# A change to a kernel

A Trainium2 kernel in Tile for eight cores. Each change is traced through the code before it is run; then its result is given, and at the end why.

## The inputs

From the reference program:

~~~python
D_MODEL = 1024
BATCH = 1
SEQ = 256
DEPTH = 2
N_SELF = DEPTH // 2
N_CROSS = DEPTH - N_SELF
N_DENSE = (DEPTH + 1) // 2
N_MOE = DEPTH // 2
CONV_WIDTH = 3
N_HEADS = 16
HEAD_DIM = D_MODEL // N_HEADS
BLOCK_Q = 128
D_FF = 2816
D_FF_EXPERT = 2816
N_EXPERTS = 8
TOP_K = 2
RMS_EPS = 1e-6
kernel_name = "yoco_shortconv_stickbreaking_moe"
_drawn_inputs = setup_float32
def setup_float32(seed: int = 0) -> dict:
    key = jax.random.key(0)
    ks = jax.random.split(key, 16)
    f32 = jnp.float32
    d = D_MODEL
    def nrm(k, shape, fan_in):
        return jax.random.normal(k, shape, f32) * (fan_in ** -0.5)
    def gain(k, shape):
        return 1.0 + 0.02 * jax.random.normal(k, shape, f32)
    return {
        "x": jax.random.normal(ks[0], (BATCH, SEQ, d), f32),
        "g_mix": gain(ks[1], (DEPTH, d)),
        "g_ffn": gain(ks[2], (DEPTH, d)),
        "g_final": gain(ks[3], (d,)),
        "a_w_in": nrm(ks[4], (N_SELF, d, 3 * d), d),
        "a_conv_w": nrm(ks[5], (N_SELF, CONV_WIDTH, d), CONV_WIDTH),
        "a_w_out": nrm(ks[6], (N_SELF, d, d), d),
        "g_kv": gain(ks[7], (d,)),
        "w_kv": nrm(ks[8], (d, 2 * d), d),
        "b_w_q": nrm(ks[9], (N_CROSS, d, d), d),
        "b_w_o": nrm(ks[10], (N_CROSS, d, d), d),
        "ffn_w_gu": nrm(ks[11], (N_DENSE, d, 2 * D_FF), d),
        "ffn_w_down": nrm(ks[12], (N_DENSE, D_FF, d), D_FF),
        "moe_w_router": nrm(ks[13], (N_MOE, d, N_EXPERTS), d),
        "moe_w_gu": nrm(ks[14], (N_MOE, N_EXPERTS, d, 2 * D_FF_EXPERT), d),
        "moe_w_down": nrm(ks[15], (N_MOE, N_EXPERTS, D_FF_EXPERT, d), D_FF_EXPERT),
    }
def setup_float32(seed=0):
    import zlib
    import numpy as np
    out = dict(_drawn_inputs(seed))
    spreads = {}
    factors = {}
    for name, (base, spread) in spreads.items():
        noise = np.random.default_rng([zlib.crc32(name.encode()), seed]).standard_normal(out[name].shape)
        drawn = base * np.exp(spread * noise) if base else spread * noise
        out[name] = __import__('jax').numpy.asarray(drawn.astype(out[name].dtype))
    for name, factor in factors.items():
        out[name] = (out[name] * factor).astype(out[name].dtype)
    return out
def setup_inputs():
    return {k: jnp.asarray(v).astype(jnp.bfloat16) for k, v in setup_float32(0).items()}
~~~

## The kernel

This version passes the check below. Lines that stand in the diff are not repeated here, as marked.

~~~python
import numpy as np
import concourse.bass as bass
from concourse import mybir
F32 = mybir.dt.float32
BF = mybir.dt.bfloat16
U32 = mybir.dt.uint32
AF = mybir.ActivationFunctionType
ALU = mybir.AluOpType
AX = mybir.AxisListType
# ... lines 10 to 17 stand in the diff
        "a_w_out": (None, None, CORES),
        "a_conv_w": (None, None, CORES),
        "b_w_q": (None, None, CORES),
        "b_w_o": (None, None, CORES),
        "ffn_w_down": (None, CORES, None),
        "moe_w_router": (None, CORES, None),
        "moe_w_gu": (None, CORES, None, None),
        "moe_w_down": (None, CORES, None, None),
        "g_ffn": (None, CORES),
    }
# ... lines 28 to 33 stand in the diff
        for e in range(9):
            selp[r * 9 + e, e] = 1.0
        selp[r * 9 + 8, 9:] = 1.0
    seld = nc.inline_tensor(selp, "selp")
    eid = nc.inline_tensor(
        np.repeat(np.arange(8, dtype=np.float32)[:, None], 128, 1)[:, :, None].copy(), "eid"
    )
    with (
        tc.sbuf_pool(name="w", bufs=1) as wp,
        tc.sbuf_pool(name="a", bufs=1) as ap,
        tc.sbuf_pool(name="rot", bufs=2) as rp,
# ... lines 45 to 51 stand in the diff
            return pq.tile([128, 512], F32, name=name, tag="aux", bufs=2)
        stream = []
        def wload(dst, src):
            d = nc.sync.dma_start(out=dst, in_=src)
            if len(stream) >= DEPTH:
                tc.add_manual_dep(d.ins, stream[-DEPTH].ins.name, sync_dep, reason="pace")
            stream.append(d)
# ... lines 59 to 84 stand in the diff
        for kk in range(2):
            wload(wout[:, kk * 4 : kk * 4 + 4, :], osrc[:, kk * 4 : kk * 4 + 4, :])
        wfg = wp.tile([128, 8, 2, 352], BF, name="wfg")
        fsrc = ins["ffn_w_gu"][0].rearrange("(k p) (t c) -> p k t c", p=128, t=2)
        for t in range(2):
            for kk in range(4):
                ks = slice(kk * 2, kk * 2 + 2)
                wload(wfg[:, ks, t, :], fsrc[:, ks, t, bass.ds(pid * 352, 352)])
        wfd = wp.tile([128, 3, 1024], BF, name="wfd")
        for kk in range(3):
            n = 96 if kk == 2 else 128
            wload(wfd[0:n, kk, :], ins["ffn_w_down"][0][kk * 128 : kk * 128 + n])
        wkv = wp.tile([128, 8, 2, 128], BF, name="wkv")
        ksrc = ins["w_kv"].rearrange("(k p) (t c) -> p k t c", p=128, t=2)
        wq = wp.tile([128, 8, 128], BF, name="wq")
        qsrc = ins["b_w_q"][0].rearrange("(k p) c -> p k c", p=128)
        wo = wp.tile([128, 8, 128], BF, name="wo")
        wosrc = ins["b_w_o"][0].rearrange("(k p) c -> p k c", p=128)
        for t in range(2):
            for kk in range(2):
                ks = slice(kk * 4, kk * 4 + 4)
                wload(wkv[:, ks, t, :], ksrc[:, ks, t, bass.ds(pid * 128, 128)])
        for w, s in ((wq, qsrc), (wo, wosrc)):
            for kk in range(2):
                ks = slice(kk * 4, kk * 4 + 4)
                wload(w[:, ks, :], s[:, ks, :])
        wr = ap.tile([128, 8], BF, name="wr")
        nc.scalar.dma_start(out=wr[:], in_=ins["moe_w_router"][0])
        gfb = ap.tile([128, 1024], BF, name="gfb")
        wload(gfb[:], ins["g_final"].rearrange("(o d) -> o d", o=1).broadcast_to([128, 1024]))
        gf1 = ap.tile([128, 128], BF, name="gf1")
        wload(gf1[:], ins["g_ffn"][1:2, :].broadcast_to([128, 128]))
        ecol = ap.tile([128, 1], F32, name="ecol")
        nc.sync.dma_start(out=ecol[:], in_=eid[bass.ds(pid, 1)].rearrange("o p f -> (o p) f"))
        sel = ap.tile([72, 137], F32, name="sel")
        nc.scalar.dma_start(out=sel[:], in_=seld[:, :])
        sel_l = sel[:, 0:9]
        sel_b = sel[:, 9:137]
        mgu = wp.tile([128, 8, 5632], BF, name="mgu")
        msrc = ins["moe_w_gu"][0, 0].rearrange("(k p) c -> p k c", p=128)
        for c in range(11):
            for t in range(2):
                c0 = t * 2816 + c * 256
                for kk in range(2):
# ... lines 129 to 142 stand in the diff
            nc.gpsimd.affine_select(
                out=t[:], in_=t[:], compare_op=op, fill=fill, base=base, pattern=[[step, 128]], channel_multiplier=cm
            )
            return t
        identb = tri("identb", BF, 0.0, 1.0, 0, 1, -1, ALU.is_equal)
# ... lines 148 to 155 stand in the diff
        nc.vector.memset(eps[:], 1e-6)
# ... lines 157 to 192 stand in the diff
            for k in range(8):
                nc.tensor.matmul(p[:, 0:256], win[:, k, t, :], hT[:, k, :], start=(k == 0), stop=(k == 7))
            pin.append(p)
            if t == 0:
                psb = aux("psb")
# ... lines 198 to 221 stand in the diff
            if stat is not None:
                st = rp.tile([72, 256], F32, name="strecv", tag="strecv")[0 : 8 * rows, :]
                bufs.append(st)
            with tc.collective(replica_groups=G, shared_outs=bufs, sems=len(bufs)) as cc:
                kw = dict(rearrange="R p S f -> S p R f") if a2a else dict(repeat="R p f -> S p R f")
# ... lines 227 to 232 stand in the diff
        def stat_row(name, xT):
            sq = ap.tile([128, 256], BF, name="sq", tag="sq")
            nc.scalar.activation(sq[:], xT, AF.Square)
            p = aux("pst")
            nc.tensor.matmul(p[0:1, 0:256], onesb[:, 0:1], sq[:], start=True, stop=True)
            st = ap.tile([9, 256], F32, name=name, tag="st", bufs=2)[0:1, :]
            nc.scalar.copy(st, p[0:1, 0:256])
            return st
        def bcast_rstd(name, lhsT, st):
            p = aux("pbc")
            nc.tensor.matmul(p[:, 0:256], lhsT, st, start=True, stop=True)
            rb = ap.tile([128, 256], F32, name=name, tag="rb", bufs=2)
            rstd_of(rb[:], p[:, 0:256])
            return rb
# ... lines 247 to 268 stand in the diff
            w = c1 - c0
            pg = psum("pg")
            for k in range(8):
                nc.tensor.matmul(pg[:w, 0:256], wfg[:, k, 0, c0:c1], h1[:, k, :], start=(k == 0), stop=(k == 7))
# ... lines 273 to 278 stand in the diff
            nc.vector.tensor_mul(g1[:w, :], pg[:w, 0:256], rb1[:w, :])
            nc.scalar.activation(sg[:w, :], g1[:w, :], AF.Silu)
            nc.vector.tensor_mul(u1[:w, :], pu[:w, 0:256], rb1[:w, :])
            nc.vector.tensor_mul(aT[:w, m, :], sg[:w, :], u1[:w, :])
        dpart = ap.tile([128, 8, 256], BF, name="dpart", tag="b4")
        for m2 in range(4):
            p = psum("pd")
            for i in range(2):
                m = m2 * 2 + i
                for k in range(3):
                    w = 96 if k == 2 else 128
                    nc.tensor.matmul(
                        p[:, i * 256 : (i + 1) * 256],
                        wfd[:w, k, m * 128 : (m + 1) * 128],
                        aT[:w, k, :],
                        start=(k == 0),
                        stop=(k == 2),
                    )
            dst = dpart[:, 2 * m2 : 2 * m2 + 2, :].rearrange("p a b -> p (a b)")
            if m2 % 2 == 0:
# ... lines 299 to 320 stand in the diff
            nc.tensor.transpose(ptt[:, j * 128 : (j + 1) * 128], x2T[:, j * 128 : (j + 1) * 128], identf[:])
        nc.vector.tensor_copy(x2t[:], ptt[:, 0:256])
        pk = psum("pk")
        for k in range(8):
            nc.tensor.matmul(pk[:, 0:256], wkv[:, k, 0, :], h2[:, k, :], start=(k == 0), stop=(k == 7))
        pqr = psum("pqr")
        for k in range(8):
            nc.tensor.matmul(pqr[:, 0:256], wq[:, k, :], h2[:, k, :], start=(k == 0), stop=(k == 7))
        rb2 = bcast_rstd("rb2", onesf[0:8, :], s2)
        ptk = aux("ptk")
        for j in range(2):
            nc.tensor.matmul(
                ptk[:, j : j + 1], s2[:, j * 128 : (j + 1) * 128], onesf[0:8, 0:1], start=True, stop=True
            )
        rt2 = ap.tile([128, 2], F32, name="rt2")
        rstd_of(rt2[:], ptk[:, 0:2])
        kT = ap.tile([128, 256], BF, name="kT")
        qT = ap.tile([128, 256], BF, name="qT")
        vv = ap.tile([128, 2, 128], BF, name="vv")
        nc.vector.tensor_mul(kT[:], pk[:, 0:256], rb2[:])
        nc.vector.scalar_tensor_tensor(qT[:], pqr[:, 0:256], 0.125, rb2[:], ALU.mult, ALU.mult)
        za, zb = [], []
        for h in range(2):
            sl = slice(h * 64, h * 64 + 64)
            z0 = psum("z0")
            z1 = psum("z1")
            nc.tensor.matmul(z0[:, 0:256], kT[sl, 0:128], qT[sl, :], start=True, stop=False)
            nc.tensor.matmul(z0[:, 0:128], identb[:], mask[:], start=False, stop=True)
            nc.tensor.matmul(z1[:, 0:128], kT[sl, 128:256], qT[sl, 128:256], start=True, stop=False)
            nc.tensor.matmul(z1[:, 0:128], identb[:], mask[:], start=False, stop=True)
            za.append(z0)
            zb.append(z1)
        pv = psum("pv")
        for j in range(2):
            for k in range(8):
                nc.tensor.matmul(
                    pv[:, j * 128 : (j + 1) * 128],
                    h2[:, k, j * 128 : (j + 1) * 128],
                    wkv[:, k, 1, :],
                    start=(k == 0),
                    stop=(k == 7),
                )
        sps = []
        for h in range(2):
            ab = ap.tile([128, 384], F32, name="ab", tag="ab", bufs=2)
            nc.scalar.activation(ab[:, 0:256], za[h][:, 0:256], AF.Abs)
            nc.scalar.activation(ab[:, 256:384], zb[h][:, 0:128], AF.Abs)
            nc.scalar.activation(ab[:], ab[:], AF.Exp, scale=-1.0)
            nc.scalar.activation(ab[:], ab[:], AF.Ln, bias=1.0)
            sp = ap.tile([128, 384], BF, name="sp", tag="sp", bufs=2)
            nc.vector.scalar_tensor_tensor(sp[:, 0:256], za[h][:, 0:256], 0.0, ab[:, 0:256], ALU.max, ALU.add)
            nc.vector.scalar_tensor_tensor(sp[:, 256:384], zb[h][:, 0:128], 0.0, ab[:, 256:384], ALU.max, ALU.add)
            sps.append(sp)
# ... lines 374 to 380 stand in the diff
            nc.tensor.matmul(
                za[h][:, 0:256], ntri[:], sp[:, 0:256], start=False, stop=True, skip_group_check=True
            )
            nc.tensor.matmul(
                za[h][:, 128:256], nones[:], sp[:, 256:384], start=False, stop=True, skip_group_check=True
            )
            nc.tensor.matmul(
                zb[h][:, 0:128], ntri[:], sp[:, 256:384], start=False, stop=True, skip_group_check=True
            )
            at = ap.tile([128, 384], BF, name="at", tag="at", bufs=2)
            nc.scalar.activation(at[:, 0:256], za[h][:, 0:256], AF.Exp)
            nc.scalar.activation(at[:, 256:384], zb[h][:, 0:128], AF.Exp)
            nc.tensor.matmul(po[sl, 0:256], vv[:, 0, sl], at[:, 0:256], start=True, stop=False)
            nc.tensor.matmul(po[sl, 128:256], vv[:, 1, sl], at[:, 256:384], start=False, stop=True)
        nc.vector.tensor_copy(omine[:], po[:, 0:256])
        oall, _ = exchange(omine[:])
        wl = ap.tile([128, 9], F32, name="wl")
        nc.vector.memset(wl[:], 0.0)
        nc.vector.tensor_copy(wl[:, 0:8], wr[:])
        on9 = ap.tile([128, 9], BF, name="on9")
        nc.vector.memset(on9[:], 0.0)
        nc.vector.memset(on9[:, 8:9], 1.0)
        p = psum("pwo")
        for k in range(8):
            nc.tensor.matmul(p[:, 0:256], wo[:, k, :], oall[:, k, :], start=(k == 0), stop=(k == 7))
        pt = psum("pwt")
        for j in range(2):
            for k in range(8):
                nc.tensor.matmul(
                    pt[:, j * 128 : (j + 1) * 128],
                    oall[:, k, j * 128 : (j + 1) * 128],
                    wo[:, k, :],
                    start=(k == 0),
                    stop=(k == 7),
                )
        x3T = ap.tile([128, 256], F32, name="x3T", tag="sg", bufs=2)
        nc.vector.tensor_add(x3T[:], p[:, 0:256], x2T[:])
# ... lines 418 to 427 stand in the diff
            gf1[:].unsqueeze(1).broadcast_to([128, 2, 128]),
            ALU.mult,
        )
        pl = aux("pl")
        nc.tensor.matmul(pl[0:9, 0:256], wl[:], x3f[:], start=True, stop=False)
        nc.tensor.matmul(pl[0:9, 0:256], on9[:], sq3[:], start=False, stop=True)
        st3 = ap.tile([9, 256], F32, name="st3", tag="st", bufs=2)
        nc.scalar.copy(st3[:], pl[0:9, 0:256])
        h3, s3 = exchange(x3g[:].rearrange("p j d -> p (j d)"), st3[:], 9)
        lg = ap.tile([128, 2, 9], F32, name="lg")
        pr = aux("pr")
        for j in range(2):
            nc.tensor.matmul(
                pr[:, j * 16 : j * 16 + 9], s3[:, j * 128 : (j + 1) * 128], sel_l, start=True, stop=True
            )
        nc.vector.tensor_copy(lg[:], pr[:, 0:32].rearrange("p (j e) -> p j e", j=2)[:, :, 0:9])
        rt3 = ap.tile([128, 2], F32, name="rt3")
        rstd_of(rt3[:], lg[:, :, 8])
        m8 = ap.tile([128, 2, 8], F32, name="m8")
        i8 = ap.tile([128, 2, 8], U32, name="i8")
        f8 = ap.tile([128, 2, 2], F32, name="f8")
        for j in range(2):
            nc.vector.max(m8[:, j, :], lg[:, j, 0:8])
            nc.vector.max_index(i8[:, j, :], m8[:, j, :], lg[:, j, 0:8])
        nc.vector.tensor_copy(f8[:], i8[:, :, 0:2])
        eq = ap.tile([128, 2, 2], F32, name="eq")
        nc.vector.tensor_scalar(eq[:], f8[:], ecol[:], None, ALU.is_equal)
        sel2 = ap.tile([128, 2], F32, name="sel2")
        nc.vector.tensor_add(sel2[:], eq[:, :, 0], eq[:, :, 1])
# ... lines 457 to 470 stand in the diff
            )
        dd = ap.tile([128, 2], F32, name="dd")
        nc.vector.tensor_sub(dd[:], m8[:, :, 1], m8[:, :, 0])
# ... lines 474 to 480 stand in the diff
        w2 = ap.tile([128, 2], F32, name="w2")
        nc.vector.tensor_mul(w2[:], ex[:], w1[:])
        gate = ap.tile([128, 2], F32, name="gate")
# ... lines 484 to 512 stand in the diff
            for i in range(2):
# ... lines 514 to 554 stand in the diff
        yr, _ = exchange(yp[:].rearrange("p s j d -> p s (j d)"), a2a=True)
        p = psum("px4")
        for k in range(8):
            nc.tensor.matmul(p[:, 0:256], identb[:], yr[:, k, :], start=(k == 0), stop=(k == 7))
        x4 = ap.tile([128, 256], F32, name="x4", tag="u1", bufs=2)
        nc.vector.tensor_add(x4[:], p[:, 0:256], x3t[:])
        pay = ap.tile([128, 130], F32, name="pay")
        nc.vector.tensor_copy(pay[:, 0:128].bitcast(BF), x4[:])
        for j in range(2):
            sqj = ap.tile([128, 128], F32, name="sqj", tag="sqj", bufs=2)
            nc.scalar.activation(
                sqj[:], x4[:, j * 128 : (j + 1) * 128], AF.Square, accum_out=pay[:, 128 + j : 129 + j]
            )
        fin, _ = exchange(pay[:], shape=(8, 130), dt=F32)
        sf = ap.tile([128, 2], F32, name="sf")
# ... lines 570 to 576 stand in the diff
                ot,
                fin[:, :, j * 64 : (j + 1) * 64].bitcast(BF),
                rf[:, j : j + 1],
                gfb[:].rearrange("p (r d) -> p r d", r=8),
                ALU.mult,
                ALU.mult,
            )
            nc.sync.dma_start(out=out[0, j * 128 : (j + 1) * 128, :], in_=ot.rearrange("p r d -> p (r d)"))
~~~

## The check

Each version is built for the chip and then run in the instruction-level simulator with its race detector on. The run must end, and the outputs must be finite and agree with the reference within bounds. A version can fail by a data race, a semaphore race, a deadlock, NaN or inf, wrong values, a read of memory that it has not written, or a refusal by the build. The simulator fills memory that was never written with NaN and refuses most reads of bytes that still belong to an earlier tile. Tile gives a tile its slot at its first write; tiles of one tag take their slots in the order in which the code first writes them, while other ready work may be reordered; a deadlock over slots is found when the kernel is built. The race detector takes semaphore waits and drains, with what follows from them, as order. Queue order serves between TensorE's matmuls and transposes, except in the row-tile case below; on another engine it does not order a compute instruction's write after an earlier compute instruction's read, whatever the distance. It also counts as data races, when nothing orders them, two engines on one PSUM bank and 32-partition quadrant, reads included; two matmuls from different row tiles of one tiling mode into one bank and quadrant; and two Pool instructions in which different Q7 cores both read or both write the same 16 partitions, the cores being counted from each operand's start partition. A wait on an engine's compute instruction covers its earlier compute instructions. Most reads of SBUF or PSUM bytes last written under another tensor's name are refused, padding included.

## Change 1, to the kernel above

~~~diff
--- before.py
+++ after.py
@@ -10,8 +10,7 @@
 CORES = ("core_a", "core_b", "hbm")
 G = [list(range(8))]
 NEG = -1.0e30
-CAP = 96
-DEPTH = 5
+DEPTH = 3
 LNEXP = "natural_log_exp_and_others"
 def input_shard_spec():
     return {
@@ -28,6 +27,7 @@
 def kernel(tc, ins, outs):
     nc = tc.nc
     out = outs[0]
+    nosync = mybir.DependencyInfo(mybir.DependencyClass.NoSync, mybir.DependencyReason.DATA)
     sync_dep = mybir.DependencyInfo(mybir.DependencyClass.Sync, mybir.DependencyReason.DATA)
     selp = np.zeros((72, 137), np.float32)
     for r in range(8):
@@ -45,7 +45,10 @@
         tc.psum_pool(name="ps", bufs=5) as pp,
         tc.psum_pool(name="ps2", bufs=1) as pq,
     ):
+        def table(name):
+            tc.keep_in_program_order(nc.scalar.preload_act_table_set(name))
         pid = nc.sync.partition_id()
+        pid_a = nc.scalar.partition_id()
         def psum(name):
             return pp.tile([128, 512], F32, name=name, tag="mm")
         def aux(name):
@@ -59,26 +62,35 @@
             return d
         x = ins["x"][0]
         xt = ap.tile([128, 2, 1024], BF, name="xt", tag="xt")
-        for j in range(2):
-            nc.sync.dma_start(out=xt[:, j, :], in_=x[j * 128 : (j + 1) * 128, :])
-        gst = ap.tile([32, 128], BF, name="gst")
-        nc.vector.memset(gst[:], 0.0)
-        nc.scalar.dma_start(out=gst[0:8, :], in_=ins["g_mix"][0].rearrange("(k p) -> k p", p=128))
-        nc.scalar.dma_start(out=gst[8:16, :], in_=ins["g_kv"].rearrange("(k p) -> k p", p=128))
-        nc.scalar.dma_start(out=gst[16:24, :], in_=ins["g_mix"][1].rearrange("(k p) -> k p", p=128))
-        nc.scalar.dma_start(out=gst[24:27, :], in_=ins["a_conv_w"][0])
-        nc.scalar.dma_start(out=gst[27:29, :], in_=ins["g_ffn"][:, :])
-        nc.scalar.preload_act_table_set(LNEXP)
+        nc.sync.dma_start(out=xt[:, 0, :], in_=x[0:128, :])
+        nc.scalar.dma_start(out=xt[:, 1, :], in_=x[128:256, :])
+        gst = ap.tile([24, 128], BF, name="gst")
+        nc.scalar.dma_start(out=gst[0:16, :], in_=ins["g_mix"].rearrange("l (k p) -> (l k) p", p=128))
+        nc.scalar.dma_start(out=gst[16:24, :], in_=ins["g_kv"].rearrange("(k p) -> k p", p=128))
+        table(LNEXP)
+        onesb = ap.tile([128, 128], BF, name="onesb")
+        nc.vector.memset(onesb[:], 1.0)
+        ones512 = onesb[:].unsqueeze(1).broadcast_to([128, 4, 128])
+        def warm(n):
+            d = pq.tile([128, 512], F32, name="warm", tag="warm")
+            for _ in range(n):
+                tc.keep_in_program_order(
+                    nc.tensor.matmul(d[:].rearrange("p (a b) -> p a b", a=4), onesb[:], ones512, start=True, stop=True)
+                )
+        warm(9)
         win = wp.tile([128, 8, 3, 128], BF, name="win")
         wsrc = ins["a_w_in"][0].rearrange("(k p) (t c) -> p k t c", p=128, t=3)
         for t in range(3):
             for kk in range(2):
                 ks = slice(kk * 4, kk * 4 + 4)
                 wload(win[:, ks, t, :], wsrc[:, ks, t, bass.ds(pid * 128, 128)])
+        gst2 = ap.tile([5, 128], BF, name="gst2")
+        nc.scalar.dma_start(out=gst2[0:3, :], in_=ins["a_conv_w"][0])
+        nc.scalar.dma_start(out=gst2[3:5, :], in_=ins["g_ffn"][:, :])
         xs = ap.tile([128, 2, 128], BF, name="xs")
-        nc.sync.dma_start(
+        nc.scalar.dma_start(
             out=xs[:],
-            in_=x.rearrange("(j p) d -> p j d", p=128)[:, :, bass.ds(pid * 128, 128)],
+            in_=x.rearrange("(j p) d -> p j d", p=128)[:, :, bass.ds(pid_a * 128, 128)],
         )
         wout = wp.tile([128, 8, 128], BF, name="wout")
         osrc = ins["a_w_out"][0].rearrange("(k p) c -> p k c", p=128)
@@ -129,14 +141,29 @@
                     ks = slice(kk * 4, kk * 4 + 4)
                     wload(mgu[:, ks, c0 : c0 + 256], msrc[:, ks, c0 : c0 + 256])
         dsrc = ins["moe_w_down"][0, 0].rearrange("(k p) c -> p k c", p=128)
-        mdn = [None] * 22
-        k0 = 0
-        for tag, n in (("md0", 4), ("md1", 4), ("md2", 3), ("wout", 1), ("win", 3), ("wfd", 3), ("wkv", 2), ("wq", 1), ("wo", 1)):
-            t = wp.tile([128, n, 1024], BF, name="mdn_" + tag, tag=tag)
-            for i in range(n):
-                wload(t[:, i, :], dsrc[:, k0 + i, :])
-                mdn[k0 + i] = t[:, i, :]
-            k0 += n
+        mdn = {}
+        for g, parts in enumerate(
+            ((("md0", 22),), (("md1", 22),), (("win", 12), ("wout", 4), ("wfd", 6)), (("wfd", 6), ("wkv", 8), ("wq", 4), ("wo", 4)))
+        ):
+            k0 = 0
+            for tag, n in parts:
+                if (g, tag) == (3, "wfd"):
+                    off = 6
+                else:
+                    off = 0
+                    t = wp.tile([128, 12 if tag == "wfd" else n, 256], BF, name="mdn_" + tag, tag=tag)
+                    if tag == "wfd":
+                        tfd = t
+                if tag == "wfd":
+                    t = tfd
+                i = 0
+                while i < n:
+                    m = min(n - i, 6 if n % 4 else 4)
+                    wload(t[:, off + i : off + i + m, :], dsrc[:, k0 + i : k0 + i + m, g * 256 : (g + 1) * 256])
+                    i += m
+                for i in range(n):
+                    mdn[g, k0 + i] = t[:, off + i, :]
+                k0 += n
         def tri(name, dt, fill, keep, base, cm, step, op):
             t = ap.tile([128, 128], dt, name=name)
             nc.gpsimd.memset(t[:], keep)
@@ -148,8 +175,6 @@
         identf = tri("identf", F32, 0.0, 1.0, 0, 1, -1, ALU.is_equal)
         onesf = ap.tile([128, 128], F32, name="onesf")
         nc.vector.memset(onesf[:], 1.0)
-        onesb = ap.tile([128, 128], BF, name="onesb")
-        nc.vector.memset(onesb[:], 1.0)
         nones = ap.tile([128, 128], BF, name="nones")
         nc.vector.memset(nones[:], -1.0)
         eps = ap.tile([128, 1], F32, name="eps")
@@ -157,36 +182,41 @@
         ntri = tri("ntri", BF, 0.0, -1.0, 0, 1, -1, ALU.is_ge)
         mask = tri("mask", BF, 0.0, NEG, 0, 1, -1, ALU.is_ge)
         utri = tri("utri", BF, 0.0, 1.0, 0, -1, 1, ALU.is_gt)
-        iot = ap.tile([128, CAP], F32, name="iot")
-        nc.gpsimd.iota(iot[:], pattern=[[1, CAP]], base=0, channel_multiplier=0, allow_small_or_imprecise_dtypes=True)
+        iot = ap.tile([128, 256], BF, name="iot")
+        nc.gpsimd.iota(iot[:], pattern=[[1, 256]], base=0, channel_multiplier=0, allow_small_or_imprecise_dtypes=True)
         def rstd_of(dst, ssq):
             n = dst.shape[0]
             nc.scalar.activation(dst, ssq, AF.Ln, scale=1.0 / 1024, bias=eps[:n, :])
             nc.scalar.activation(dst, dst, AF.Exp, scale=-0.5)
-        gps = pq.tile([128, 1024], BF, name="gps", tag="aux", bufs=2)
-        nc.tensor.transpose(gps[:, 0:32], gst[:], identb[0:32, 0:32])
-        gv = ap.tile([128, 32], F32, name="gv")
-        nc.vector.tensor_copy(gv[:], gps[:, 0:32])
         ssq0 = ap.tile([128, 2], F32, name="ssq0")
         junk = ap.tile([128, 1024], BF, name="junk", tag="ys")
         hT = ap.tile([128, 8, 256], BF, name="hT", tag="b4")
+        tps = []
         for j in range(2):
             tp = pp.tile([128, 8, 128], BF, name="tp", tag="mm")
             for k in range(8):
                 nc.tensor.transpose(tp[:, k, :], xt[:, j, k * 128 : (k + 1) * 128], identb[:])
-            js = slice(j * 128, (j + 1) * 128)
-            nc.vector.tensor_tensor(
-                hT[:, 0:5, js], tp[:, 0:5, :], gv[:, 0:5].unsqueeze(2).broadcast_to([128, 5, 128]), ALU.mult
-            )
-            for k in range(5, 8):
-                nc.scalar.mul(hT[:, k, js], tp[:, k, :], gv[:, k : k + 1])
+            tps.append(tp)
+        gps = pq.tile([128, 1024], BF, name="gps", tag="aux", bufs=2)
+        nc.tensor.transpose(gps[:, 0:24], gst[:], identb[0:24, 0:24])
+        gv = ap.tile([128, 24], F32, name="gv")
+        nc.vector.tensor_copy(gv[:], gps[:, 0:24])
+        for kh in range(2):
+            ks = slice(kh * 4, kh * 4 + 4)
+            for j in range(2):
+                nc.vector.tensor_tensor(
+                    hT[:, ks, j * 128 : (j + 1) * 128],
+                    tps[j][:, ks, :],
+                    gv[:, ks].unsqueeze(2).broadcast_to([128, 4, 128]),
+                    ALU.mult,
+                )
         for j in range(2):
             nc.scalar.activation(junk[:], xt[:, j, :], AF.Square, accum_out=ssq0[:, j : j + 1])
         rs0 = ap.tile([128, 2], F32, name="rs0")
         rstd_of(rs0[:], ssq0[:])
         dg = ap.tile([128, 2, 128], F32, name="dg", tag="dg")
         for j in range(2):
-            nc.gpsimd.tensor_scalar_mul(dg[:, j, :], identf[:], rs0[:, j : j + 1])
+            nc.scalar.mul(dg[:, j, :], identf[:], rs0[:, j : j + 1])
         pin = []
         for t in range(3):
             p = psum("pin")
@@ -198,24 +228,28 @@
                 nc.tensor.matmul(
                     psb[:, 0:256], onesf[:], dg[:].rearrange("p j t -> p (j t)"), start=True, stop=True
                 )
+                gps2 = pq.tile([128, 1024], BF, name="gps2", tag="aux", bufs=2)
+                nc.tensor.transpose(gps2[:, 0:5], gst2[:], identb[0:5, 0:5])
+                gv2 = ap.tile([128, 5], F32, name="gv2")
+                nc.scalar.copy(gv2[:], gps2[:, 0:5])
+        rbq = ap.tile([128, 256], F32, name="rbq", tag="g1", bufs=2)
+        nc.scalar.activation(rbq[:], psb[:, 0:256], AF.Square)
         rb0 = ap.tile([128, 256], F32, name="rb0", tag="rb", bufs=2)
         nc.scalar.copy(rb0[:], psb[:, 0:256])
-        rbq = ap.tile([128, 256], F32, name="rbq", tag="g1", bufs=2)
-        nc.gpsimd.tensor_mul(rbq[:], rb0[:], rb0[:])
         t1 = ap.tile([128, 256], F32, name="t1", tag="g1", bufs=2)
         u = ap.tile([128, 258], F32, name="u")
         nc.vector.memset(u[:, 0:2], 0.0)
         nc.vector.tensor_mul(t1[:], pin[0][:, 0:256], rbq[:])
         nc.vector.tensor_mul(u[:, 2:258], pin[1][:, 0:256], t1[:])
         cv = ap.tile([128, 256], F32, name="cv", tag="u1", bufs=2)
-        nc.vector.tensor_scalar_mul(cv[:], u[:, 2:258], gv[:, 26:27])
-        nc.vector.scalar_tensor_tensor(cv[:], u[:, 1:257], gv[:, 25:26], cv[:], ALU.mult, ALU.add)
-        nc.vector.scalar_tensor_tensor(cv[:], u[:, 0:256], gv[:, 24:25], cv[:], ALU.mult, ALU.add)
+        nc.vector.tensor_scalar_mul(cv[:], u[:, 2:258], gv2[:, 2:3])
+        nc.vector.scalar_tensor_tensor(cv[:], u[:, 1:257], gv2[:, 1:2], cv[:], ALU.mult, ALU.add)
+        nc.vector.scalar_tensor_tensor(cv[:], u[:, 0:256], gv2[:, 0:1], cv[:], ALU.mult, ALU.add)
         t3 = ap.tile([128, 256], F32, name="t3", tag="sg", bufs=2)
         nc.vector.tensor_mul(t3[:], pin[2][:, 0:256], rb0[:])
-        ym = ap.tile([128, 256], BF, name="ym")
+        ym = ap.tile([128, 256], BF, name="ym", tag="mine", bufs=2)
         nc.vector.tensor_mul(ym[:], cv[:], t3[:])
-        def exchange(mine, stat=None, rows=0, a2a=False, shape=(8, 256), dt=BF):
+        def exchange(mine, stat=None, rows=0, a2a=False, shape=(8, 256), dt=BF, nwarm=8):
             dst = rp.tile([128, *shape], dt, name="recv", tag="recv")
             bufs = [dst[:]]
             st = None
@@ -227,6 +261,7 @@
                 cc.remote_dma_broadcast_einops(dst[:], mine, remote_sem=cc.sems[0], **kw)
                 if stat is not None:
                     cc.remote_dma_broadcast_einops(st, stat, remote_sem=cc.sems[1], repeat="R p f -> S (R p) f")
+                warm(nwarm)
                 for s, b in zip(cc.sems, bufs):
                     cc.wait_inc(s, 16, acquire=[b])
             return dst, st
@@ -247,22 +282,20 @@
         yall, _ = exchange(ym[:])
         xres = ap.tile([128, 256], F32, name="xres", tag="xres")
         xg = ap.tile([128, 256], F32, name="xg", tag="xg")
-        tps = pq.tile([128, 1024], BF, name="tps", tag="aux", bufs=2)
-        for j in range(2):
-            nc.tensor.transpose(tps[:, j * 128 : (j + 1) * 128], xs[:, j, :], identb[:])
-        nc.scalar.copy(xres[:], tps[:, 0:256])
-        nc.scalar.mul(xg[:], tps[:, 0:256], gv[:, 27:28])
+        txs = pq.tile([128, 1024], BF, name="txs", tag="aux", bufs=2)
+        for j in range(2):
+            nc.tensor.transpose(txs[:, j * 128 : (j + 1) * 128], xs[:, j, :], identb[:])
+        nc.scalar.copy(xres[:], txs[:, 0:256])
+        nc.scalar.mul(xg[:], txs[:, 0:256], gv2[:, 3:4])
         p = psum("po")
         for k in range(8):
             nc.tensor.matmul(p[:, 0:256], wout[:, k, :], yall[:, k, :], start=(k == 0), stop=(k == 7))
-        x1g = ap.tile([128, 256], BF, name="x1g")
-        nc.vector.scalar_tensor_tensor(x1g[:], p[:, 0:256], gv[:, 27:28], xg[:], ALU.mult, ALU.add)
+        x1g = ap.tile([128, 256], BF, name="x1g", tag="mine", bufs=2)
+        nc.vector.scalar_tensor_tensor(x1g[:], p[:, 0:256], gv2[:, 3:4], xg[:], ALU.mult, ALU.add)
         x1T = ap.tile([128, 256], F32, name="x1T", tag="xT", bufs=2)
         nc.vector.tensor_add(x1T[:], p[:, 0:256], xres[:])
         st1 = stat_row("st1", x1T[:])
         h1, s1 = exchange(x1g[:], st1, 1)
-        rb1 = bcast_rstd("rb1", onesf[0:8, :], s1)
-        nc.scalar.preload_act_table_set("silu_and_others")
         aT = ap.tile([128, 3, 256], BF, name="aT", tag="aT")
         for m in range(3):
             c0, c1 = m * 128, min(352, m * 128 + 128)
@@ -273,6 +306,9 @@
             pu = psum("pu")
             for k in range(8):
                 nc.tensor.matmul(pu[:w, 0:256], wfg[:, k, 1, c0:c1], h1[:, k, :], start=(k == 0), stop=(k == 7))
+            if m == 0:
+                rb1 = bcast_rstd("rb1", onesf[0:8, :], s1)
+                table("silu_and_others")
             g1 = ap.tile([128, 256], F32, name="g1", tag="g1", bufs=2)
             sg = ap.tile([128, 256], F32, name="sg", tag="sg", bufs=2)
             u1 = ap.tile([128, 256], F32, name="u1", tag="u1", bufs=2)
@@ -299,22 +335,22 @@
                 nc.vector.tensor_copy(dst, p[:])
             else:
                 nc.scalar.copy(dst, p[:])
-        nc.scalar.preload_act_table_set(LNEXP)
+        table(LNEXP)
         dall, _ = exchange(dpart[:], a2a=True)
         p = psum("px2")
         for k in range(8):
             nc.tensor.matmul(p[:, 0:256], identb[:], dall[:, k, :], start=(k == 0), stop=(k == 7))
-        x2b = ap.tile([128, 256], BF, name="x2b")
+        x2b = ap.tile([128, 256], BF, name="x2b", tag="mine", bufs=2)
         nc.vector.tensor_add(x2b[:], p[:, 0:256], x1T[:])
         x2T = ap.tile([128, 256], F32, name="x2T", tag="xT", bufs=2)
         nc.vector.tensor_add(x2T[:], p[:, 0:256], x1T[:])
         st2 = stat_row("st2", x2T[:])
         for k in range(8):
-            nc.vector.tensor_scalar_mul(wkv[:, k], wkv[:, k], gv[:, 8 + k : 9 + k])
-            nc.vector.tensor_scalar_mul(wq[:, k], wq[:, k], gv[:, 16 + k : 17 + k])
+            nc.vector.tensor_scalar_mul(wkv[:, k], wkv[:, k], gv[:, 16 + k : 17 + k])
+            nc.vector.tensor_scalar_mul(wq[:, k], wq[:, k], gv[:, 8 + k : 9 + k])
         h2, s2 = exchange(x2b[:], st2, 1)
         x2g = ap.tile([128, 256], F32, name="x2g", tag="xg")
-        nc.vector.tensor_scalar_mul(x2g[:], x2T[:], gv[:, 28:29])
+        nc.vector.tensor_scalar_mul(x2g[:], x2T[:], gv2[:, 4:5])
         x2t = ap.tile([128, 256], F32, name="x2t", tag="xres")
         ptt = aux("ptt")
         for j in range(2):
@@ -374,7 +410,7 @@
         for j in range(2):
             nc.vector.tensor_scalar_mul(vv[:, j, :], pv[:, j * 128 : (j + 1) * 128], rt2[:, j : j + 1])
         po = aux("poh")
-        omine = ap.tile([128, 256], BF, name="omine")
+        omine = ap.tile([128, 256], BF, name="omine", tag="mine", bufs=2)
         for h in range(2):
             sl = slice(h * 64, h * 64 + 64)
             sp = sps[h]
@@ -418,10 +454,10 @@
         sq3 = ap.tile([128, 256], BF, name="sq3", tag="sq")
         nc.scalar.activation(sq3[:], x3T[:], AF.Square)
         x3f = ap.tile([128, 256], F32, name="x3f", tag="g1", bufs=2)
-        nc.vector.scalar_tensor_tensor(x3f[:], p[:, 0:256], gv[:, 28:29], x2g[:], ALU.mult, ALU.add)
+        nc.vector.scalar_tensor_tensor(x3f[:], p[:, 0:256], gv2[:, 4:5], x2g[:], ALU.mult, ALU.add)
         x3t = ap.tile([128, 256], F32, name="x3t")
         nc.vector.tensor_add(x3t[:], pt[:, 0:256], x2t[:])
-        x3g = ap.tile([128, 2, 128], BF, name="x3g")
+        x3g = ap.tile([128, 2, 128], BF, name="x3g", tag="mine", bufs=2)
         nc.vector.tensor_tensor(
             x3g[:],
             x3t[:].rearrange("p (j d) -> p j d", j=2),
@@ -457,14 +493,41 @@
         selb = ap.tile([128, 2], BF, name="selb")
         nc.vector.tensor_copy(selb[:], sel2[:])
         ppos = aux("ppos")
+        nc.tensor.matmul(ppos[:, 2:3], onesb[:], selb[:, 0:1], start=True, stop=False)
+        nc.tensor.matmul(ppos[:, 2:3], onesb[:], selb[:, 1:2], start=False, stop=True)
         nc.tensor.matmul(ppos[:, 0:1], utri[:], selb[:, 0:1], start=True, stop=True)
         nc.tensor.matmul(ppos[:, 1:2], utri[:], selb[:, 1:2], start=True, stop=False)
         nc.tensor.matmul(ppos[:, 1:2], onesb[:], selb[:, 0:1], start=False, stop=True)
+        cnt = ap.tile([1, 2], F32, name="cnt")
+        nc.vector.tensor_scalar(cnt[:, 0:1], ppos[0:1, 2:3], 64.0, None, ALU.max)
+        nc.vector.tensor_scalar(cnt[:, 1:2], ppos[0:1, 2:3], 128.5, 511.0, ALU.is_gt, ALU.mult)
+        nc.vector.tensor_scalar_add(cnt[:, 1:2], cnt[:, 1:2], 1.0)
+        cnti = ap.tile([1, 2], mybir.dt.int32, name="cnti")
+        nc.vector.tensor_copy(cnti[:], cnt[:])
+        n_pe = nc.tensor.value_load(cnti[0:1, 0:1], min_val=64, max_val=256)
+        o_pe = nc.tensor.value_load(cnti[0:1, 1:2], min_val=1, max_val=512)
+        n_dv = nc.vector.value_load(cnti[0:1, 0:1], min_val=64, max_val=256)
+        sr = [nc.tensor.shape_register(i) for i in range(2)]
+        ms = [nc.tensor.move_shape([sr[0]], [[(1, n_pe)]]), nc.tensor.move_shape([sr[1]], [[(1, o_pe)]])]
+        n_ac = nc.scalar.value_load(cnti[0:1, 0:1], min_val=64, max_val=256)
+        srd = [nc.vector.shape_register(i) for i in range(2)]
+        msd = nc.vector.move_shape(srd, [[(1, n_dv)], [(1, n_dv), (256, 2)]])
+        sra = nc.scalar.shape_register(0)
+        msa = nc.scalar.move_shape([sra], [[(1, n_ac), (256, 2)]])
+        def dcopy(i, out, in_):
+            d = nc.vector.tensor_copy(out.shape_from_register(srd[i]), in_.shape_from_register(srd[i]))
+            tc.add_manual_dep(d.ins, msd.ins.name, nosync, reason="shape")
+        def dact(out, in_, func):
+            d = nc.scalar.activation(out.shape_from_register(sra), in_.shape_from_register(sra), func)
+            tc.add_manual_dep(d.ins, msa.ins.name, nosync, reason="shape")
+        def dmm(i, out, lhsT, rhs, **kw):
+            d = nc.tensor.matmul(out.shape_from_register(sr[i]), lhsT, rhs.shape_from_register(sr[i]), **kw)
+            tc.add_manual_dep(d.ins, ms[i].ins.name, nosync, reason="shape")
         pen = ap.tile([128, 2], F32, name="pen")
         nc.vector.tensor_scalar(pen[:], sel2[:], -4096.0, 4096.0, ALU.mult, ALU.add)
         pos = ap.tile([128, 2], F32, name="pos")
         nc.vector.tensor_add(pos[:], ppos[:, 0:2], pen[:])
-        Pm = ap.tile([128, 2, CAP], BF, name="Pm")
+        Pm = ap.tile([128, 2, 256], BF, name="Pm", tag="ab", bufs=2)
         for j in range(2):
             nc.vector.tensor_scalar(
                 Pm[:, j, :], iot[:], pos[:, j : j + 1], rt3[:, j : j + 1], ALU.is_equal, ALU.mult
@@ -474,7 +537,7 @@
         nc.vector.tensor_mul(dd[:], dd[:], rt3[:])
         ex = ap.tile([128, 2], F32, name="ex")
         nc.scalar.activation(ex[:], dd[:], AF.Exp)
-        nc.scalar.preload_act_table_set("silu_and_others")
+        table("silu_and_others")
         w1 = ap.tile([128, 2], F32, name="w1")
         nc.vector.tensor_scalar_add(w1[:], ex[:], 1.0)
         nc.vector.reciprocal(w1[:], w1[:])
@@ -484,29 +547,36 @@
         nc.vector.tensor_mul(gate[:], eq[:, :, 0], w1[:])
         nc.vector.tensor_mul(w2[:], eq[:, :, 1], w2[:])
         nc.vector.tensor_add(gate[:], gate[:], w2[:])
-        hs = ap.tile([128, 8, CAP], BF, name="hs", tag="aT")
-        for r2 in range(2):
+        hs = ap.tile([128, 8, 256], BF, name="hs", tag="xt")
+        for r2 in range(4):
             pgt = psum("pgt")
-            for r in range(4):
+            for r in range(2):
                 for j in range(2):
-                    nc.tensor.matmul(
-                        pgt[:, r * CAP : (r + 1) * CAP],
-                        h3[:, r2 * 4 + r, j * 128 : (j + 1) * 128],
+                    dmm(
+                        0,
+                        pgt[:, r * 256 : (r + 1) * 256],
+                        h3[:, r2 * 2 + r, j * 128 : (j + 1) * 128],
                         Pm[:, j, :],
                         start=(j == 0),
                         stop=(j == 1),
                     )
-            dst = hs[:, r2 * 4 : r2 * 4 + 4, :].rearrange("p a b -> p (a b)")
-            if r2 == 0:
-                nc.vector.tensor_copy(dst, pgt[:, 0 : 4 * CAP])
+            dst = hs[:, r2 * 2 : r2 * 2 + 2, :].rearrange("p a b -> p (a b)")
+            if r2 % 2 == 0:
+                dcopy(1, dst, pgt[:])
             else:
-                nc.scalar.copy(dst, pgt[:, 0 : 4 * CAP])
-        PG = ap.tile([128, 2, CAP], BF, name="PG")
+                dact(dst, pgt[:], AF.Copy)
+        PG = ap.tile([128, 2, 256], BF, name="PG", tag="ab", bufs=2)
         for j in range(2):
             nc.vector.tensor_scalar(
                 PG[:, j, :], iot[:], pos[:, j : j + 1], gate[:, j : j + 1], ALU.is_equal, ALU.mult
             )
-        ea = ap.tile([128, 22, CAP], BF, name="ea")
+        ea = wp.tile([128, 22, 256], BF, name="ea", tag="wfg")
+        sgs, ups = [], []
+        for i in range(2):
+            sgs.append(ap.tile([128, 512], BF, name="sgm", tag="sg", bufs=2))
+            ups.append(ap.tile([128, 512], BF, name="upm", tag="g1", bufs=2))
+            nc.gpsimd.memset(sgs[i][:], 0.0)
+            nc.gpsimd.memset(ups[i][:], 0.0)
         for mm in range(0, 22, 2):
             pg = psum("pg")
             pu = psum("pu")
@@ -514,41 +584,80 @@
                 m = mm + i
                 for p, o in ((pg, 0), (pu, 2816)):
                     for k in range(8):
-                        nc.tensor.matmul(
-                            p[:, i * CAP : (i + 1) * CAP],
+                        dmm(
+                            0,
+                            p[:, i * 256 : (i + 1) * 256],
                             mgu[:, k, o + m * 128 : o + (m + 1) * 128],
                             hs[:, k, :],
                             start=(k == 0),
                             stop=(k == 7),
                         )
-            sg = ap.tile([128, 256], F32, name="sg", tag="sg", bufs=2)
-            nc.scalar.activation(sg[:, 0 : 2 * CAP], pg[:, 0 : 2 * CAP], AF.Silu)
-            nc.vector.tensor_mul(
-                ea[:, mm : mm + 2, :].rearrange("p a b -> p (a b)"), pu[:, 0 : 2 * CAP], sg[:, 0 : 2 * CAP]
-            )
+            sg, up = sgs[mm // 2 % 2], ups[mm // 2 % 2]
+            dact(sg[:], pg[:], AF.Silu)
+            dcopy(1, up[:], pu[:])
+            nc.vector.tensor_mul(ea[:, mm : mm + 2, :].rearrange("p a b -> p (a b)"), up[:], sg[:])
         pgT = pq.tile([128, 1024], BF, name="pgT", tag="aux", bufs=2)
-        for j in range(2):
-            nc.tensor.transpose(pgT[:CAP, j * 128 : (j + 1) * 128], PG[:, j, :], identb[:])
-        PGT = ap.tile([CAP, 2, 128], BF, name="PGT")
-        nc.vector.tensor_copy(PGT[:].rearrange("p a b -> p (a b)"), pgT[:CAP, 0:256])
-        py = [psum("py0"), psum("py1")]
-        for k in range(22):
-            for n in range(2):
+        for h in range(2):
+            for j in range(2):
+                nc.tensor.transpose(
+                    pgT[:, h * 256 + j * 128 : h * 256 + (j + 1) * 128], PG[:, j, h * 128 : (h + 1) * 128], identb[:]
+                )
+        PGT = ap.tile([128, 2, 256], BF, name="PGT")
+        nc.vector.tensor_copy(PGT[:].rearrange("p a b -> p (a b)"), pgT[:, 0:512])
+        table(LNEXP)
+        yT = ap.tile([128, 8, 256], BF, name="yT", tag="b4")
+        nc.gpsimd.memset(yT[:], 0.0)
+        py = {}
+        def down(db, k0, k1):
+            if k0 == 0:
+                py[db] = psum("py")
+            for k in range(k0, k1):
+                dmm(
+                    0,
+                    py[db][:, 0:256],
+                    mdn[db // 2, k][:, (db % 2) * 128 : (db % 2) * 128 + 128],
+                    ea[:, k, :],
+                    start=(k == 0),
+                    stop=(k == 21),
+                )
+            if k1 == 22:
+                dcopy(0, yT[:, db, :], py[db][:, 0:256])
+        ys = ap.tile([128, 2, 1024], BF, name="ys", tag="ys")
+        def turn(n):
+            tp = pq.tile([128, 2, 4, 128], BF, name="tpy", tag="aux", bufs=2)
+            for i in range(4):
+                for h in range(2):
+                    nc.tensor.transpose(tp[:, h, i, :], yT[:, n * 4 + i, h * 128 : (h + 1) * 128], identb[:])
+            nc.vector.tensor_copy(ys[:, 0, n * 512 : n * 512 + 512], tp[:, 0].rearrange("p a b -> p (a b)"))
+            nc.scalar.copy(ys[:, 1, n * 512 : n * 512 + 512], tp[:, 1].rearrange("p a b -> p (a b)"))
+        for db in range(3):
+            down(db, 0, 20)
+        for db in range(3):
+            down(db, 20, 22)
+        for db in range(3, 6):
+            down(db, 0, 22)
+        turn(0)
+        for db in range(6, 8):
+            down(db, 0, 22)
+        turn(1)
+        yp = ap.tile([128, 8, 2, 128], BF, name="yp", tag="xt")
+        for n in range(2):
+            for j in range(2):
+                p = psum("pc")
                 nc.tensor.matmul(
-                    py[n][:CAP, :], ea[:, k, :], mdn[k][:, n * 512 : (n + 1) * 512], start=(k == 0), stop=(k == 21)
-                )
-        nc.scalar.preload_act_table_set(LNEXP)
-        ys = ap.tile([CAP, 2, 512], BF, name="ys", tag="ys")
-        nc.vector.tensor_copy(ys[:, 0, :], py[0][:CAP, :])
-        nc.scalar.copy(ys[:, 1, :], py[1][:CAP, :])
-        yp = ap.tile([128, 8, 2, 128], BF, name="yp", tag="b4")
-        for j in range(2):
-            for n in range(2):
-                p = psum("pc")
-                nc.tensor.matmul(p[:], PGT[:, j, :], ys[:, n, :], start=True, stop=True)
+                    p[:], PGT[:, 0, j * 128 : (j + 1) * 128], ys[:, 0, n * 512 : n * 512 + 512], start=True, stop=False
+                )
+                dmm(
+                    1,
+                    p[:],
+                    PGT[:, 1, j * 128 : (j + 1) * 128],
+                    ys[:, 1, n * 512 : n * 512 + 512],
+                    start=False,
+                    stop=True,
+                )
                 dst = yp[:, n * 4 : n * 4 + 4, j, :]
                 src = p[:].rearrange("p (a b) -> p a b", a=4)
-                if n == 0:
+                if j == 0:
                     nc.vector.tensor_copy(dst, src)
                 else:
                     nc.scalar.copy(dst, src)
@@ -570,7 +679,7 @@
         nc.vector.tensor_reduce(sf[:], fin[:, :, 128:130].rearrange("p r j -> p j r"), AX.X, ALU.add)
         rf = ap.tile([128, 2], F32, name="rf")
         rstd_of(rf[:], sf[:])
-        ot2 = ap.tile([128, 2, 8, 128], BF, name="ot2", tag="xt")
+        ot2 = ap.tile([128, 2, 8, 128], BF, name="ot2", tag="b4")
         for j in range(2):
             ot = ot2[:, j]
             nc.vector.scalar_tensor_tensor(
~~~

### Trace

1. The diff, in order.
   - `CAP` goes; `DEPTH` 5→3 paces `wload`.
   - `nosync`, `table()` and `pid_a` are added.
   - `xt` loads are split over two queues. `gst` becomes [24,128]; `gst2` [5,128] is new.
   - `warm()` takes a PSUM tag "warm". `onesb` moves up.
   - `xs` is loaded from the scalar queue.
   - `mdn` is regrouped into four 256-column groups over md0, md1, win, wout, wfd, wkv, wq, wo.
   - `iot` becomes 256 wide in BF. The `gps`/`tps` order and `hT` products change, and `dg` and `rbq` move to ScalarE.
   - `gv` indices change. Tag "mine" (2 slots) carries five payloads. `exchange` gains warm matmuls.
   - `rb1` moves inside `m == 0`.
   - Count, registers, `dmm`/`dcopy`/`dact` are new. `Pm`, `PG`, `hs`, `ea`, `sgm`, `ys`, `yp`, `ot2` change tag or shape; `upm` and `yT` are new.

2. Gain rows. `g_mix` [2,1024] as `l (k p) -> (l k) p` fills rows 0–15, and `g_kv` fills 16–23. All 24 rows are written, so the zero memset is not missed. After transposition `gv[:, 0:8]` is mix 0, 8–15 is mix 1 and 16–23 is kv. `wkv` now uses `16 + k` and `wq` uses `8 + k`, which match. `gst2` rows 0–2 are conv and 3–4 are `g_ffn`. Old 24, 25, 26, 27, 28 map to 0, 1, 2, 3, 4, and each use agrees.

3. Does the odd transpose `gps2[:, 0:5]` spoil something? The Trainium skill's PSUM page says a 2-byte transpose writes pairs, an odd count zeroing the half-word after it. That is column 5 of a 1024-wide tile, which `nc.scalar.copy(gv2[:], gps2[:, 0:5])` does not read. Closed.

4. PSUM slots. "mm" has 5, "aux" 2, "warm" 1: 8 banks exactly. At the front, `tp` twice and `pin` three times make 5. In aux, `gps`, `psb`, `gps2` come in that order; `gps` is freed by the copy to `gv`, so `psb` and `gps2` can live together. `txs` then waits on readers of `psb` (`rbq`, `rb0`) or of `gps2` (`gv2`), which need nothing from `txs`. No cycle.

5. Warm matmuls. `onesb` is memset before `warm(9)`; output 4×128 fp32 is one bank, written by the PE alone and never read. Inside `exchange` they stand after the sends and before `wait_inc`, and need only `onesb`, their place in PE's program order and the slot of the previous `warm` tile, all traced earlier, so a wait cannot depend on them in a circle.

6. `mdn` coverage. n=22 gives m = 6, 6, 6, 4; n=12 gives 4, 4, 4; n=6 gives 6. Group 2: win 0–11, wout 12–15, wfd 16–21. Group 3: wfd 0–5 at offset 6, wkv 6–13, wq 14–17, wo 18–21. Both reach 22. `tfd` has 12 rows, so rows 6–11 hold group 3. Sizes: win 12·512 = 6144 B equals 8·3·128·2; wout 2048; wfd 6144; wkv 4096; wq and wo 2048. md0+md1 = 22528, which equals the old 8192+8192+6144. `ea` 22·512 = 11264 equals `wfg` 8·2·352·2.

7. Could the pace and the reused slots deadlock? The slot order win, wout, wfd, wkv, wq, wo is all behind readers that use only weights loaded earlier in `stream`. `gfb`, `gf1`, `ecol` and `mgu` come before them. `stream[-3]` is always an earlier load. Closed.

8. "ap" space. `ys` grows 2048 B, `PGT` and `iot` 640 B together, small tiles a few bytes. `ea` (4224 B), three "mine" slots' worth (1536 B) and `Pm`/`PG` (768 B) leave. The net shrinks.

9. Tag reuse. xt: `xt`, `hs`, `yp`; `yp` comes after the last `hs` matmul. b4: `hT`, `dpart`, `yT`, `ot2`; `ot2` comes after `turn(1)`. ab: two `ab`, then `Pm`, `PG`, 1024 B in 1536. `x3T` and `x3f` are finished before the second `sgm` and `upm` take their slots of sg and g1. "mine": `x2b` takes the slot of `ym`, whose consumer is the first exchange, long complete. No later tile is needed to free the earlier one whose slot it takes.

10. Count. `ppos[:, 2:3]` is opened and closed before `ppos[:, 0:1]` with start; that start clears bits in the bank, not data, as the skill's PSUM page states, so the finished sum stays. `ppos[:, 1:2]` starts after that and its second matmul accumulates on its own set bit. `cnt` is max(count, 64) and 1 or 512, inside the `min_val`/`max_val` limits. Both elements of `cnti` are written before `value_load`.

11. Registers. `dmm`, `dcopy` and `dact` each carry a NoSync edge from their `move_shape` on their own engine. PE shape 0 is n, 1 is o. DVE shape 1 is n by two blocks of step 256; ACT has the same. For n=64, `pgt` columns 0–63 and 256–319 are written and exactly those copied to `hs`; matmuls on `hs[:, k, :]` read 0–63. For n=256 all are.

12. Is an unwritten column read afterwards? `tensor_mul(ea..., up[:], sg[:])` reads all 512 columns. `sgs` and `ups` are memset to 0 in both slots, and later trips write the same n, so columns beyond n stay 0. Trip mm=0 uses pair 0, mm=2 pair 1, mm=20 pair 0. `yT` is memset in full before `dcopy(0, ...)`, so `turn` reads defined values.

13. Selection width. `iot` values 0–255 are exact in bf16; unselected tokens get at least 4096 and match nothing. `PG` is fully written, and `pgT` places slot half h, token half j at `h * 256 + j * 128`, so `PGT[:, h, j*128...]` is slots by tokens. All 256 slots now fit.

14. Down products. `mdn[db // 2, k]` columns `(db % 2) * 128` give output rows of block db. Three `py` groups stay open over k 0–19 in separate banks, then close. With `pg`/`pu` of mm=20 that needs five slots. `turn(0)` after db=5 reads 0–3; `turn(1)` after db=7 reads 4–7.

15. Final combine. The first `pc` matmul writes all 512 columns with start. The second adds o columns. If count ≤ 128, `PGT[:, 1]` and `ys[:, 1]` are zeros, so o=1 adds 0. If count > 128, o=512 adds the rest.

16. In `turn`, VectorE and ScalarE both read bank `tp`. Could they collide? They access one tile, and Tile serialises any two engines on one bank within a tensor. Closed.

17. Activation tables. `rb1` uses Ln and Exp, and `table("silu_and_others")` stands after it in program order; the Silu calls follow. `table(LNEXP)` stands after the last `dact(sg...)`. `dact(..., AF.Copy)` runs under the silu set; the skill's ScalarE page puts copy in every set.

18. New operands. ScalarE reading `psb` in PSUM for `rbq` is legal, and `dg` on ScalarE takes a [128,1] fp32 scale. The GpSimd memsets are in SBUF, all from partition 0. `pid_a` belongs to the engine that issues the `xs` load.

19. Weighing: no step leaves a fault. The riskiest new access is the full-width multiply over register-shaped writes; the two `nc.gpsimd.memset` lines per pair close it. What remains is whether the builder accepts register shapes in every use. The forecast is that it passes.

Verdict before the run: it passes the check (chance of passing: 77 in 100).

### Result

The version passed the check.

## Why change 1 passed

A near version read memory that it had not written, or went out of bounds:

~~~text
concourse.bass_interp.WorkerFailure: Worker process crashed during simulation: 1 (exit code 1), 2 (exit code 1), 3 (exit code 1), 4 (exit code 1), 5 (exit code 1), 6 (exit code 1), 7 (exit code 1), 8 (exit code 1)
Worker 1 raised RuntimeError: Attempt to read data for psum tensor pgt_880 (id: 48) accessed memory that's potentially conflicting with
- pd_527 (line 53, id: 25)
- z1_644 (line 53, id: 36)
(The other workers' errors are in this exception's `raised`, and on stderr.)
~~~

From that version to this one:

~~~diff
--- before.py
+++ after.py
@@ -510,6 +510,15 @@
         sr = [nc.tensor.shape_register(i) for i in range(2)]
         ms = [nc.tensor.move_shape([sr[0]], [[(1, n_pe)]]), nc.tensor.move_shape([sr[1]], [[(1, o_pe)]])]
-        srd = nc.vector.shape_register(0)
-        msd = nc.vector.move_shape([srd], [[(1, n_dv)]])
+        n_ac = nc.scalar.value_load(cnti[0:1, 0:1], min_val=64, max_val=256)
+        srd = [nc.vector.shape_register(i) for i in range(2)]
+        msd = nc.vector.move_shape(srd, [[(1, n_dv)], [(1, n_dv), (256, 2)]])
+        sra = nc.scalar.shape_register(0)
+        msa = nc.scalar.move_shape([sra], [[(1, n_ac), (256, 2)]])
+        def dcopy(i, out, in_):
+            d = nc.vector.tensor_copy(out.shape_from_register(srd[i]), in_.shape_from_register(srd[i]))
+            tc.add_manual_dep(d.ins, msd.ins.name, nosync, reason="shape")
+        def dact(out, in_, func):
+            d = nc.scalar.activation(out.shape_from_register(sra), in_.shape_from_register(sra), func)
+            tc.add_manual_dep(d.ins, msa.ins.name, nosync, reason="shape")
         def dmm(i, out, lhsT, rhs, **kw):
             d = nc.tensor.matmul(out.shape_from_register(sr[i]), lhsT, rhs.shape_from_register(sr[i]), **kw)
@@ -554,7 +563,7 @@
             dst = hs[:, r2 * 2 : r2 * 2 + 2, :].rearrange("p a b -> p (a b)")
             if r2 % 2 == 0:
-                nc.vector.tensor_copy(dst, pgt[:])
+                dcopy(1, dst, pgt[:])
             else:
-                nc.scalar.copy(dst, pgt[:])
+                dact(dst, pgt[:], AF.Copy)
         PG = ap.tile([128, 2, 256], BF, name="PG", tag="ab", bufs=2)
         for j in range(2):
@@ -563,4 +572,10 @@
             )
         ea = wp.tile([128, 22, 256], BF, name="ea", tag="wfg")
+        sgs, ups = [], []
+        for i in range(2):
+            sgs.append(ap.tile([128, 512], BF, name="sgm", tag="sg", bufs=2))
+            ups.append(ap.tile([128, 512], BF, name="upm", tag="g1", bufs=2))
+            nc.gpsimd.memset(sgs[i][:], 0.0)
+            nc.gpsimd.memset(ups[i][:], 0.0)
         for mm in range(0, 22, 2):
             pg = psum("pg")
@@ -578,7 +593,8 @@
                             stop=(k == 7),
                         )
-            sg = ap.tile([128, 512], BF, name="sgm", tag="sg", bufs=2)
-            nc.scalar.activation(sg[:], pg[:], AF.Silu)
-            nc.vector.tensor_mul(ea[:, mm : mm + 2, :].rearrange("p a b -> p (a b)"), pu[:], sg[:])
+            sg, up = sgs[mm // 2 % 2], ups[mm // 2 % 2]
+            dact(sg[:], pg[:], AF.Silu)
+            dcopy(1, up[:], pu[:])
+            nc.vector.tensor_mul(ea[:, mm : mm + 2, :].rearrange("p a b -> p (a b)"), up[:], sg[:])
         pgT = pq.tile([128, 1024], BF, name="pgT", tag="aux", bufs=2)
         for h in range(2):
@@ -606,8 +622,5 @@
                 )
             if k1 == 22:
-                d = nc.vector.tensor_copy(
-                    yT[:, db, :].shape_from_register(srd), py[db][:, 0:256].shape_from_register(srd)
-                )
-                tc.add_manual_dep(d.ins, msd.ins.name, nosync, reason="shape")
+                dcopy(0, yT[:, db, :], py[db][:, 0:256])
         ys = ap.tile([128, 2, 1024], BF, name="ys", tag="ys")
         def turn(n):
~~~

The riskiest place is a PSUM tile that the register-shaped matmuls fill only in part. `dmm(0, ...)` writes `n_pe` columns of each 256-column block, and the rest of the bank still holds what earlier tiles of tag "mm" left. A full-width read would take those bytes too.

The near version did that with `nc.vector.tensor_copy(dst, pgt[:])` and `nc.scalar.copy(dst, pgt[:])`. Its message names `pgt_880` against `pd_527` and `z1_644`. The instruction is not printed; the first full copy of a `pgt` is the likely one. Its `AF.Silu` of `pg[:]` and its multiply on `pu[:]` had the same fault, not run that far.

Here `dcopy(1, ...)` and `dact` read `[(1, n), (256, 2)]`, the columns that the matmuls wrote. The engines load the same `cnti[0:1, 0:1]`. `ea` is still multiplied at full width, but from `up` and `sg` in SBUF, whose tails the Pool memsets set to zero. `yT` likewise has its memset before `dcopy(0, ...)`.

The deciding rule is the check's: most reads of bytes that still belong to an earlier tile are refused. In the near version the stale columns enter `hs` and `ea` beyond n, where `dmm` does not read, so a wrong result on a chip looks unlikely; not run.

The trace in hindsight. The forecast was right. Steps 11 and 12 decided it: for n=64 the copies take columns 0–63 and 256–319, and the two zeroed pairs define the rest of the full multiply.

Step 8 is false in one count: "small tiles a few bytes" omits `gst2`, 128 bf16 values or 256 B per partition. Its conclusion stands: the removed 4224 + 1536 + 768 = 6528 B exceed the growth, about 2.9 KiB.

The result settles step 19's open doubt, whether the builder takes register shapes in matmul, copy and activation. It also settles, for this build and simulator only, the slot orders argued in steps 4, 7 and 9.

To carry over. When matmul widths become run-time values, check that every read of the PSUM tile is limited by the same count, unless a full-width matmul wrote the whole tile first, and that any later full-width read comes from a buffer whose tail was written first.
